# A change to a kernel

A Trainium2 kernel in raw Bass for eight cores. Each change is traced through the code before it is run; then its result is given, and at the end why.

## The reference

~~~python
import math
import jax, jax.numpy as jnp
from jax import lax
D_MODEL = 1024
BATCH = 8
SEQ = 2048
DEPTH = 2
N_A = max(1, DEPTH // 2)
N_B = DEPTH - N_A
D_CONV = D_MODEL
CONV_K = 3
N_HEADS = 16
HEAD_DIM = D_MODEL // N_HEADS
D_ATTN = N_HEADS * HEAD_DIM
Q_BLOCK = 128
EPS = 1e-6
def rmsnorm(x, g):
    xf = x.astype(jnp.float32)
    y = xf * lax.rsqrt(jnp.mean(xf * xf, axis=-1, keepdims=True) + EPS)
    return (y * g.astype(jnp.float32)).astype(x.dtype)
def modulation(c, w, b, n):
    m = jax.nn.silu(c) @ w + b
    return jnp.split(m, n, axis=-1)
def modulated_norm(x, g, shift, scale):
    return rmsnorm(x, g) * (1.0 + scale[:, None, :]) + shift[:, None, :]
def causal_dwconv(u, w):
    return lax.conv_general_dilated(
        u, w[:, None, :].astype(u.dtype), window_strides=(1,),
        padding=[(CONV_K - 1, 0)], dimension_numbers=("NWC", "WIO", "NWC"),
        feature_group_count=u.shape[-1])
def short_conv_layer(x, c, mod_w, mod_b, norm_g, w_in, conv_w, w_out):
    shift, scale, gate = modulation(c, mod_w, mod_b, 3)
    h = modulated_norm(x, norm_g, shift, scale)
    proj = h @ w_in
    b_gate, c_gate, u, z = jnp.split(proj, 4, axis=-1)
    y = b_gate * causal_dwconv(c_gate * u, conv_w)
    y = y * jax.nn.silu(z)
    return x + gate[:, None, :] * (y @ w_out)
def stick_breaking_attention(q, k, v):
    seq = q.shape[2]
    inv_sqrt_d = 1.0 / math.sqrt(q.shape[-1])
    outs = []
    for i in range(seq // Q_BLOCK):
        q0 = i * Q_BLOCK
        kend = q0 + Q_BLOCK
        qb = q[:, :, q0:kend].astype(jnp.float32)
        kb = k[:, :, :kend].astype(jnp.float32)
        vb = v[:, :, :kend]
        z = jnp.einsum('bhqd,bhkd->bhqk', qb, kb) * inv_sqrt_d
        qpos = q0 + jnp.arange(Q_BLOCK)[:, None]
        kpos = jnp.arange(kend)[None, :]
        mask = kpos < qpos
        log_beta = jax.nn.log_sigmoid(z)
        log_1m_beta = jnp.where(mask, log_beta - z, 0.0)
        suffix = lax.cumsum(log_1m_beta, axis=3, reverse=True) - log_1m_beta
        a = jnp.where(mask, jnp.exp(log_beta + suffix), 0.0)
        outs.append(jnp.einsum('bhqk,bhkd->bhqd', a.astype(vb.dtype), vb))
    return jnp.concatenate(outs, axis=2)
def split_heads(t):
    b, s, _ = t.shape
    return t.reshape(b, s, N_HEADS, HEAD_DIM).transpose(0, 2, 1, 3)
def stick_breaking_layer(x, c, k, v, mod_w, mod_b, norm_g, w_qz, w_out):
    shift, scale, gate = modulation(c, mod_w, mod_b, 3)
    h = modulated_norm(x, norm_g, shift, scale)
    proj = h @ w_qz
    q, z = jnp.split(proj, 2, axis=-1)
    o = stick_breaking_attention(split_heads(q), k, v)
    b, _, s, _ = o.shape
    o = o.transpose(0, 2, 1, 3).reshape(b, s, D_ATTN)
    o = o * jax.nn.silu(z)
    return x + gate[:, None, :] * (o @ w_out)
def setup_inputs(seed: int = 0) -> dict:
    key = jax.random.key(seed)
    ks = jax.random.split(key, 20)
    D = D_MODEL
    nrm = lambda k, shape, s: jax.random.normal(k, shape, jnp.float32) * s
    return {
        "x": nrm(ks[0], (BATCH, SEQ, D), 1.0),
        "c": nrm(ks[1], (BATCH, D), 1.0),
        "a_mod_w": nrm(ks[2], (N_A, D, 3 * D), 0.02),
        "a_mod_b": nrm(ks[3], (N_A, 3 * D), 0.01),
        "a_norm_g": 1.0 + nrm(ks[4], (N_A, D), 0.02),
        "a_w_in": nrm(ks[5], (N_A, D, 4 * D_CONV), D ** -0.5),
        "a_conv_w": nrm(ks[6], (N_A, CONV_K, D_CONV), CONV_K ** -0.5),
        "a_w_out": nrm(ks[7], (N_A, D_CONV, D), D_CONV ** -0.5),
        "kv_mod_w": nrm(ks[8], (D, 2 * D), 0.02),
        "kv_mod_b": nrm(ks[9], (2 * D,), 0.01),
        "kv_norm_g": 1.0 + nrm(ks[10], (D,), 0.02),
        "w_kv": nrm(ks[11], (D, 2 * D_ATTN), D ** -0.5),
        "b_mod_w": nrm(ks[12], (N_B, D, 3 * D), 0.02),
        "b_mod_b": nrm(ks[13], (N_B, 3 * D), 0.01),
        "b_norm_g": 1.0 + nrm(ks[14], (N_B, D), 0.02),
        "b_w_qz": nrm(ks[15], (N_B, D, 2 * D_ATTN), D ** -0.5),
        "b_w_out": nrm(ks[16], (N_B, D_ATTN, D), D_ATTN ** -0.5),
        "final_norm_g": 1.0 + nrm(ks[17], (D,), 0.02),
    }
def reference(x, c, a_mod_w, a_mod_b, a_norm_g, a_w_in, a_conv_w, a_w_out,
              kv_mod_w, kv_mod_b, kv_norm_g, w_kv,
              b_mod_w, b_mod_b, b_norm_g, b_w_qz, b_w_out, final_norm_g):
    k = v = None
    for layer in range(DEPTH):
        if layer < N_A:
            x = short_conv_layer(x, c, a_mod_w[layer], a_mod_b[layer], a_norm_g[layer],
                                 a_w_in[layer], a_conv_w[layer], a_w_out[layer])
        else:
            if layer == N_A:
                kv_shift, kv_scale = modulation(c, kv_mod_w, kv_mod_b, 2)
                hkv = modulated_norm(x, kv_norm_g, kv_shift, kv_scale)
                k_flat, v_flat = jnp.split(hkv @ w_kv, 2, axis=-1)
                k, v = split_heads(k_flat), split_heads(v_flat)
            j = layer - N_A
            x = stick_breaking_layer(x, c, k, v, b_mod_w[j], b_mod_b[j], b_norm_g[j],
                                     b_w_qz[j], b_w_out[j])
    return rmsnorm(x, final_norm_g)
~~~

## The kernel

This version passes the check below. Parts that the changes do not touch are left out, as marked.

~~~python
import contextlib
import numpy as np
import concourse.bass as bass
import concourse.mybir as mybir
from concourse.bass_utils import run_bass_kernel_spmd
F32 = mybir.dt.float32
BF16 = mybir.dt.bfloat16
AF = mybir.ActivationFunctionType
ALU = mybir.AluOpType
D = 1024
S = 2048
NB = 8
TT = 512
NTT = S // TT
EPS = 1e-6
NSTG = 6
RING = 4096
ARENA = 52336
NX, NL, NZG = 5, 3, 6
NY, NSQ = 14, 4
GMA, GMKV, GMB = 0, 8, 16
GORDER = [1, 2, 3, 0]
CHUNKS = list(range(8, 16)) + list(range(0, 8)) + list(range(16, 64))
REDUCES = {8: 4, 9: 4, 10: 4, 11: 4, 12: 3, 13: 3, 14: 3, 15: 2, 16: 4, 17: 3, 18: 3, 19: 3, 20: 4, 21: 4}
OUTS = {11: (0, 0, 3), 12: (0, 3, 6), 13: (0, 6, 8), 17: (1, 0, 3), 18: (1, 3, 6), 19: (1, 6, 8), 25: (2, 0, 3), 26: (2, 3, 6), 27: (2, 6, 8)}
NORMS = [(0, 0), (1, 0), (2, 0), (3, 0), (0, 1), (1, 1), (2, 1), (3, 1)]
SQUARES = {1: 3, 2: 11, 3: 15, 4: 18, 5: 21, 6: 28}
NORMALIZE = {7: 1, 15: 2, 22: 3}
POOL_NORMALIZE = {22: (4, 0, 3), 23: (4, 3, 6), 24: (4, 6, 8), 25: (5, 0, 3), 26: (5, 3, 6), 27: (5, 6, 8)}
def squares_in(k):
    return [(no, c) for no, k0 in SQUARES.items() for c in {0: (0, 1), 1: (2, 3, 4), 2: (5, 6, 7)}.get(k - k0, ())]
EMAX = 2.0 ** 31
ZMAX = 2.0 ** 60
class Task:
    def __init__(self, kind, jh, tt=0, jo=0, nsteps=1, bank=True, free_at=1, after=()):
        self.kind, self.jh, self.tt, self.jo = kind, jh, tt, jo
        self.nsteps, self.bank, self.free_at = nsteps, bank, free_at
        self.after, self.bankno = list(after), 7
        self.bank_free, self.at, self.done = None, {}, False
COUNTS = {
    ("prep", 0): ["prep", "prep"], ("prep", 1): ["b3", "b3", "b3"],
# ... lines 42 to 49 left out
FREED_BY = {"prep": "b3", "k": "kq", "q": "kq", "v": "vev", "z": "zb", "out": "xb", "fin": "ln"}
class Waits:
    def __init__(self, e):
        self.e, self.passed = e, {}
    def wait_ge(self, sem, value):
        if value > self.passed.get(sem.name, 0):
            self.passed[sem.name] = value
            self.e.wait_ge(sem, value)
def make_units():
    return [(jh, qt, b) for jh in range(8) for qt in range(4) for b in range(2 * qt + 1, -1, -1)]
class Plan:
    def __init__(self, units, counts):
# ... lines 62 to 66 left out
        self.queue, self.outs, self.inflight = [], [], []
# ... lines 68 to 73 left out
        for s in range(-4, n + 2):
# ... lines 75 to 89 left out
            if self.outs and self.outs[0][0] <= s:
                self.start(self.outs, s, self.early[s])
            self.advance(self.second[s])
            if self.queue and self.queue[0][0] <= s:
                self.start(self.queue, s, self.main[s])
            else:
                self.start(self.outs, s, self.main[s])
        where = self.main[n + 1]
        while self.queue or self.outs or self.inflight:
            self.start(self.outs, 10 ** 6, where)
            self.start(self.queue, 10 ** 6, where)
            self.advance(where)
    def add(self, ready, task):
        self.queue.append([ready, task])
        self.task[(task.kind, task.jh, task.tt)] = task
    def queue_pair(self, jh, ready):
        if jh == 0:
            self.add(ready, Task("prep", 0, nsteps=6))
        for tt in range(NTT):
            self.add(ready, Task("k", jh, tt, nsteps=2, after=[self.task[("prep", jh, 0)]] if tt == 0 else ()))
            self.add(ready, Task("q", jh, tt, nsteps=2))
            self.add(ready, Task("v", jh, tt, nsteps=2))
            self.add(ready, Task("z", jh, tt, nsteps=6))
        if jh + 2 < 8:
            self.add(ready, Task("load", jh + 2, bank=False))
        if jh + 1 < 8:
            self.add(ready, Task("prep", jh + 1, nsteps=6))
    def front_part(self):
        prep = self.queue.pop(0)[1]
        prep.bankno = 6
        for i in range(prep.nsteps):
            self.step(prep, i, self.front_prep)
        tasks = [t for _, t in self.queue if t.kind in "kqvz"]
        self.queue = [e for e in self.queue if e[1] not in tasks]
        sums = [Task("sum", 0, 3, jo, nsteps=4, bank=False) for jo in range(8)]
        norm = Task("norm", 0, 3, nsteps=3, bank=False)
        freed = {}
        begin = {i: [t] for i, t in enumerate(tasks[:12])}
        begin.update({14 + i: [t] for i, t in enumerate(tasks[12:])})
        for i in range(8):
            begin[i].append(sums[i])
        begin[11].append(norm)
        for i in range(24):
            self.advance(self.front)
            for t in begin.get(i, ()):
                if t.bank:
                    p = tasks.index(t)
                    t.bankno = (128 + p) % 6
                    t.bank_free = ("gemm", 128 + p - 6) if p < 6 else (FREED_BY[tasks[p - 6].kind], tasks[p - 6].at[FREED_BY[tasks[p - 6].kind]])
                self.step(t, 0, self.front)
                self.inflight.append([t, 1])
        assert not self.inflight
        self.bank_busy, self.freed = False, None
    def end_chain(self, s, jh, qt):
        if jh % 4 == 3:
            outs = [Task("out", jh // 4, qt, jo, nsteps=2) for jo in range(8)]
            self.outs += [[s + 1, t] for t in outs]
            if jh == 3 and qt == 3:
                self.outs.append([s + 1, Task("wo", 1, bank=False, after=outs)])
            if jh == 7:
                self.outs.append([s + 1, Task("fin", jh, qt, nsteps=8, free_at=4, after=outs)])
        if qt == 3 and jh + 2 < 8:
            self.queue_pair(jh + 2, s)
    def step(self, task, i, where):
        where.append((task, i))
        for name in COUNTS.get((task.kind, i), ()):
            self.cnt[name] = self.cnt.get(name, 0) + 1
            task.at[name] = self.cnt[name]
        if task.bank and i == task.free_at:
            self.freed = (FREED_BY[task.kind], task.at[FREED_BY[task.kind]])
            self.bank_busy = False
        if i == task.nsteps - 1:
            task.done = True
    def advance(self, where):
        for ent in list(self.inflight):
            self.step(ent[0], ent[1], where)
            ent[1] += 1
            if ent[0].done:
                self.inflight.remove(ent)
    def start(self, queue, s, where):
        while queue and queue[0][0] <= s:
            t = queue[0][1]
            if (t.bank and self.bank_busy) or any(not a.done for a in t.after):
                return
            queue.pop(0)
# ... lines 175 to 181 left out
    def ensure(self, keys, where):
        while not all(k in self.task and self.task[k].done for k in keys):
            self.advance(where)
            self.start(self.queue, 10 ** 6, where)
def b_is_last(unit):
    return unit[2] == 0
def build_nc():
    nc = bass.Bass("TRN2", target_bir_lowering=False, dynamic_dma_scratch_size=RING)
    dram = lambda name, shape, kind: nc.dram_tensor(name, shape, F32, kind=kind).ap()
# ... lines 191 to 197 left out
    wBo_d = dram("wBo", [8, 128, D], "ExternalInput")
    out_d = dram("outT", [128, 8, S], "ExternalOutput")
    st = contextlib.ExitStack()
    with st:
        sb = lambda name, shape, dt: st.enter_context(nc.sbuf_tensor(name, shape, dt))
# ... lines 203 to 208 left out
        wch = sb("wch_sb", [128, 2, 8, 512], BF16)
        wo = sb("wo_sb", [128, 2, D], BF16)
        cst = sb("cst_sb", [128, 3, 128], BF16)
        scratch = sb("scratch_sb", [128, ARENA], BF16)
        ps = st.enter_context(nc.psum_tensor("ps", [128, 8, 512], F32))
        def carver(at0=0):
            at = [at0]
            def carve(shape, dt):
                n = int(np.prod(shape))
                n16 = (n * (2 if dt == F32 else 1) + 15) // 16 * 16
                assert at[0] + n16 <= ARENA
                ap = scratch[:, at[0]:at[0] + n16]
                at[0] += n16
                if dt == F32:
                    ap = ap.bitcast(F32)
                ap = ap[:, 0:n]
                if len(shape) == 2:
                    ap = ap.rearrange("p (a b) -> p a b", a=shape[0])
                elif len(shape) == 3:
                    ap = ap.rearrange("p (a b c) -> p a b c", a=shape[0], b=shape[1])
                elif len(shape) == 4:
                    ap = ap.rearrange("p (a b c d) -> p a b c d", a=shape[0], b=shape[1], c=shape[2])
                return ap
            return carve
        cb_ = carver()
        zg = cb_([NZG, S], BF16)
        kT = cb_([2, S], BF16)
        qT = cb_([2, S], BF16)
        Vt = cb_([2, 16, 128], BF16)
        cb_ = carver(6 * S * 2)
        woB = cb_([2, D], BF16)
        mask = cb_([2, 256], BF16)
        Pb = cb_([2, 2, TT], BF16)
        cb_ = carver(6 * S * 2 + 6 * D)
        vbias = cb_([2, 128], F32)
        bias3 = cb_([2, 4], F32)
        nbz = cb_([2, 1], F32)
        ez = cb_([1, TT], F32)[:, 0, :]
        zb = cb_([1, TT], F32)[:, 0, :]
        Xb = cb_([NX, 2, 2, TT], BF16)
        DLb = cb_([NL, 2, TT], BF16)
        ca = carver()
        wchX = ca([6, 8, 512], BF16)
        woX = ca([6, D], BF16)
        crep = ca([1, D], F32)[:, 0, :]
        csb = ca([2, TT], F32)
        acc = csb
        szb = ca([2, TT], F32)
        bsb = ca([1, TT], F32)[:, 0, :]
        cu = ca([2, TT + 2], F32)
        carry = ca([8, 2], F32)
        bias4 = ca([8, 4], F32)
        yj = ca([NY, TT], BF16)
        sq = ca([NSQ, TT], BF16)
        rstd = ca([2, TT], F32)
        shbc = ca([8, 128], BF16)
        sqF = wch[:, 0, 0:3, :]
        rstdF = wch[:, 0, 4:8, :].rearrange("p a b -> p (a b)").bitcast(F32).rearrange("p (a b) -> p a b", a=2)
        WCH = lambda k: wch[:, k] if k < 2 else wchX[:, k - 2]
        WO = lambda k: wo[:, k] if k < 2 else woX[:, k - 2]
        buf_of = lambda i: i % NSTG if i < 36 else 4 + i % 2
        nth_of = [sum(buf_of(i2) == buf_of(i) for i2 in range(i + 1)) for i in range(64)]
        def stage(i):
            b = buf_of(i)
            if b < 4:
                return xT[:, 2 * b:2 * b + 2, 3 * TT:]
            return xn[:, 3, 4 * (b - 4):4 * (b - 3), :].rearrange("p a b -> p (a b)").bitcast(F32).rearrange("p (a b) -> p a b", a=2)
        WOB = lambda k: wo[:, k] if k < 2 else woB[:, k - 2]
        U, SL, ONES = cst[:, 0, :], cst[:, 1, :], cst[:, 2, :]
        tl = lambda t: slice(t * TT, (t + 1) * TT)
        sem = lambda name: st.enter_context(nc.semaphore(name))
        s_c, s_v = sem("s_c"), sem("s_v")
        s_x = [sem("s_x%d" % t) for t in range(NTT)]
        s_m = [sem("s_modin%d" % k) for k in range(NSTG)]
        s_w = [sem("s_w%d" % k) for k in range(8)]
        s_wo = [sem("s_wo%d" % k) for k in range(8)]
        s_wob = sem("s_wob")
        s_res = sem("s_res")
        s_cst, s_gate, s_nP, s_zc, s_zg = sem("s_cst"), sem("s_gate"), sem("s_nP"), sem("s_zc"), sem("s_zg")
        s_silc, s_sq, s_ln, s_rst = sem("s_silc"), sem("s_sq"), sem("s_ln"), sem("s_rst")
        s_csb, s_sz, s_bs, s_acc, s_halo, s_carry = (sem("s_" + k) for k in ("csb", "sz", "bs", "acc", "halo", "carry"))
        s_E, s_L, s_P = sem("s_E"), sem("s_L"), sem("s_P")
        s_kq, s_ez, s_zb, s_zl, s_zs = sem("s_kq"), sem("s_ez"), sem("s_zb"), sem("s_zl"), sem("s_zs")
        s_red, s_mod, s_der, s_nA, s_nB = sem("s_red"), sem("s_mod"), sem("s_der"), sem("s_nA"), sem("s_nB")
        s_zero, s_b4 = sem("s_zero"), sem("s_b4")
        s_cu, s_t1, s_t2, s_y, s_xa = sem("s_cu"), sem("s_t1"), sem("s_t2"), sem("s_y"), sem("s_xa")
        s_b3, s_fold, s_vev, s_xb, s_fx = sem("s_b3"), sem("s_fold"), sem("s_vev"), sem("s_xb"), sem("s_fx")
        s_min, s_M, s_F, s_T, s_D, s_A, s_oz = (sem("s_" + k) for k in ("min", "M", "F", "T", "D", "A", "oz"))
        s_st, s_prepA, s_g, s_oA = sem("s_st"), sem("s_prepA"), [sem("s_g%d" % g) for g in range(4)], sem("s_oA")
        s_prep, s_pj, s_out = sem("s_prep"), sem("s_pj"), sem("s_out")
        s_qk, s_m1, s_av = sem("s_qk"), sem("s_m1"), sem("s_av")
        freed_sem = {"b3": s_b3, "kq": s_kq, "vev": s_vev, "zb": s_zb, "xb": s_xb, "ln": s_ln}
        units = make_units()
        n = len(units)
        plan = Plan(units, {"sq": 64, "st": 64, "ln": 8, "rst": 8})
        c0_of = lambda u: max(0, 256 * (units[u][2] - 2 * units[u][1]))
        first = lambda u: units[u][2] == 2 * units[u][1] + 1
        last = lambda u: units[u][2] == 0
        masked = lambda u: units[u][2] >= 2 * units[u][1]
        m_upto = [0]
        for u in range(n):
            m_upto.append(m_upto[-1] + masked(u))
        gate = lambda jh, qt: zg[:, jh % NZG, tl(qt)]
        BG = ps[:, 7, :]
        bank = lambda t: ps[:, t.bankno, :]
        emptied = [s_csb, s_cu, s_sz, s_bs]
        def bank_emptied(w, no):
            if no >= 0:
                w.wait_ge(emptied[no % 4], no // 4 + 1)
        def normalized(w, tt):
            if tt < 2:
                w.wait_ge(s_nP, 8 * (tt + 1))
            else:
                w.wait_ge(s_nB, 8 * (tt - 1))
        def pool(e):
            w = Waits(e)
            e.memset(cst[:], 1.0).then_inc(s_cst, 1)
            w.wait_ge(s_cst, 1)
# ... lines 327 to 330 left out
            def load(src, j, dst, sem_w):
                for h in range(2):
                    e.dma_start(out=dst[:, 4 * h:4 * h + 4, :], in_=src[j, :, 4 * h:4 * h + 4, :]).then_inc(sem_w, 16)
# ... lines 334 to 341 left out
            for k in range(32):
# ... lines 343 to 345 left out
                if k in POOL_NORMALIZE:
                    no, c0, c1 = POOL_NORMALIZE[k]
                    tt = NORMS[no][0]
                    w.wait_ge(s_rst, no + 1)
                    w.wait_ge(s_g[3], 8 * (tt + 1))
                    w.wait_ge(s_xa, 8 * (tt + 1))
                    for c in range(c0, c1):
                        e.tensor_tensor(out=xn[:, tt, c, :], in0=xT[:, c, tl(tt)], in1=rstd[:, no % 2, :], op=ALU.mult).then_inc(s_nP, 1)
                if k in (25, 26):
                    w.wait_ge(s_g[3], k)
                    load(wB_d, k - 25, wch[:, k - 25], s_w[k - 25])
            def part(items):
                for t, i in items:
                    if t.kind == "load":
                        buf = t.jh % 2
                        w.wait_ge(s_pj, 16 * (t.jh - 1))
                        load(wB_d, t.jh, wch[:, buf], s_w[buf])
                    elif t.kind == "wo":
                        w.wait_ge(s_out, 32)
                        for j in range(4):
                            e.dma_start(out=WOB(j), in_=wBo_d[4 + j]).then_inc(s_wob, 16)
                    elif t.kind == "z" and i == 2:
                        w.wait_ge(s_ez, t.at["ez"])
                        e.tensor_scalar(out=ez, in0=ez, scalar1=ZMAX, scalar2=None, op0=ALU.min).then_inc(s_zc, 1)
                    elif t.kind == "z" and i == 5:
                        w.wait_ge(s_zb, t.at["zb"])
                        w.wait_ge(s_zs, t.at["zs"])
                        if t.jh >= NZG:
                            w.wait_ge(s_out, 8 * (t.tt + 1))
                        e.tensor_tensor(out=gate(t.jh, t.tt), in0=zb, in1=ez, op=ALU.mult).then_inc(s_zg, 1)
            part(plan.front)
            w.wait_ge(s_oA, 32)
            e.memset(mask, 1.0).then_inc(s_cst, 1)
            w.wait_ge(s_cst, 4)
            e.affine_select(out=mask, in_=mask, pattern=[[-1, 2], [1, 256]], compare_op=ALU.is_gt, fill=0.0, base=0,
                            channel_multiplier=-2).then_inc(s_cst, 1)
            for j in range(4):
                e.dma_start(out=WOB(j), in_=wBo_d[j]).then_inc(s_wob, 16)
            for s in range(-4, n + 2):
                part(plan.first[s])
                part(plan.early[s])
                part(plan.second[s])
                part(plan.main[s])
        def sync(e):
            w = Waits(e)
            def x_in(t):
                e.dma_start(out=xT[:, :, tl(t)], in_=xT_d[:, :, tl(t)]).then_inc(s_x[t], 16)
            e.dma_start(out=crep[:], in_=crep_d).then_inc(s_c, 16)
            e.dma_start(out=vecs[:], in_=vecs_d).then_inc(s_v, 16)
# ... lines 395 to 412 left out
            for s in range(-4, n + 2):
                for t, i in plan.first[s] + plan.second[s] + plan.main[s]:
                    if t.kind == "fin" and i == 7:
                        w.wait_ge(s_fx, t.at["fx"])
                        e.dma_start(out=out_d[:, :, tl(t.tt)], in_=xT[:, :, tl(t.tt)]).then_inc(s_res, 16)
            w.wait_ge(s_res, 16 * NTT)
        def tensor(e):
            w = Waits(e)
            def stats(no, cs, src):
                for c in cs:
                    w.wait_ge(s_sq, 8 * no + c + 1)
                    if c == 0 and no > 0:
                        w.wait_ge(s_ln, no)
                    e.matmul(ps[:, 7, :], lhsT=ONES, rhs=src[:, c % src.shape[1], :], start=(c == 0), stop=(c == 7)).then_inc(s_st, 1)
            def out_a(tt, jo):
                w.wait_ge(s_y, 8 * (tt + 1))
                if tt == 0 and jo == 0:
# ... lines 430 to 434 left out
                if 8 * tt + jo > 0:
                    w.wait_ge(s_xa, 8 * tt + jo)
                for j in range(8):
                    i = e.matmul(ps[:, 6, :], lhsT=WO(j)[:, jo * 128:(jo + 1) * 128], rhs=yj[:, (8 * tt + j) % NY, :], start=(j == 0), stop=(j == 7))
                i.then_inc(s_oA, 1)
            def prep_a(j):
                w.wait_ge(s_w[j], 32)
                w.wait_ge(s_der, 2)
                if j > 0:
                    w.wait_ge(s_b4, j)
                for g in range(4):
                    for kc in range(8):
                        i = e.matmul(ps[:, 6, g:g + 1], lhsT=WCH(j)[:, kc, g * 128:(g + 1) * 128], rhs=derb[:, kc:kc + 1],
                                     start=(kc == 0), stop=(kc == 7))
                i.then_inc(s_prepA, 1)
            def bank_free(t):
                if t.kind == "prep" and t.jh == 0:
                    w.wait_ge(s_xa, 24)
                elif t.bank_free is not None and t.bank_free[0] == "gemm":
                    bank_emptied(w, t.bank_free[1])
                elif t.bank_free is not None:
                    w.wait_ge(freed_sem[t.bank_free[0]], t.bank_free[1])
                else:
                    w.wait_ge(s_ln, 8)
            def part(items):
                for t, i in items:
                    buf = t.jh % 2
                    if i == 0 and t.bank:
                        bank_free(t)
                    if t.kind == "prep" and i == 0:
                        w.wait_ge(s_w[buf], 32 * (t.jh // 2 + 2))
                        w.wait_ge(s_der, 14)
                        for g in range(4):
                            for kc in range(8):
                                m = e.matmul(bank(t)[:, g:g + 1], lhsT=wch[:, buf, kc, g * 128:(g + 1) * 128],
                                             rhs=derb[:, (8 if g < 2 else 16) + kc:(8 if g < 2 else 16) + kc + 1],
                                             start=(kc == 0), stop=(kc == 7))
                        m.then_inc(s_prep, 1)
                        for kc in range(8):
                            m = e.matmul(bank(t)[:, 128:256], lhsT=shbc[:, kc, :], rhs=wch[:, buf, kc, 128:256], start=(kc == 0), stop=(kc == 7))
                        m.then_inc(s_prep, 1)
                    elif t.kind in ("k", "q", "z") and i == 0:
                        g = {"k": 0, "q": 2, "z": 3}[t.kind]
                        w.wait_ge(s_fold, 16 * (t.jh + 1))
                        normalized(w, t.tt)
                        for kc in range(8):
                            m = e.matmul(bank(t), lhsT=wch[:, buf, kc, g * 128:(g + 1) * 128], rhs=xn[:, t.tt, kc, :],
                                         start=(kc == 0), stop=(kc == 7))
                        m.then_inc(s_pj, 1)
                    elif t.kind == "v" and i == 0:
                        w.wait_ge(s_fold, 16 * (t.jh + 1))
                        normalized(w, t.tt)
                        for ii in range(4):
                            k0 = (ii // 2) * 256 + ii % 2
                            for kc in range(8):
                                m = e.matmul(bank(t)[:, ii * 128:(ii + 1) * 128], lhsT=xn[:, t.tt, kc, k0:k0 + 255:2],
                                             rhs=wch[:, buf, kc, 128:256], start=(kc == 0), stop=(kc == 7))
                        m.then_inc(s_pj, 1)
                    elif t.kind == "out" and i == 0:
                        w.wait_ge(s_wob, 64 * (t.jh + 1))
                        w.wait_ge(s_oz, 4 * (4 * t.jh + 3) + t.tt + 1)
                        for j in range(4):
                            m = e.matmul(bank(t), lhsT=WOB(j)[:, t.jo * 128:(t.jo + 1) * 128], rhs=gate(4 * t.jh + j, t.tt),
                                         start=(j == 0), stop=(j == 3))
                        m.then_inc(s_out, 1)
                    elif t.kind == "fin" and i in (1, 2, 3):
                        stats(8 + t.tt, {1: (0, 1, 2), 2: (3, 4, 5), 3: (6, 7)}[i], sqF)
                    elif t.kind == "sum" and i == 0:
                        out_a(3, t.jo)
                    elif t.kind == "sum" and i == 3:
                        stats(7, [t.jo], sq)
            w.wait_ge(s_cst, 3)
            stats(0, range(8), sq)
            for k in range(32):
                tt, j = k // 8, k % 8
                sums = squares_in(k - 1)
                outs = list(range(*OUTS[k][1:])) if k in OUTS else []
                if 1 <= k < 8:
                    prep_a(j)
# ... lines 514 to 536 left out
            for s in range(-4, n + 2):
# ... lines 538 to 556 left out
                if 0 <= u < n:
                    jh, qt, b = units[u]
                    if first(u) and plan.chain_of[u] > 0:
                        w.wait_ge(s_oz, plan.chain_of[u])
                    w.wait_ge(s_A, u + 1)
                    w.wait_ge(s_vev, 4 * jh + b // 2 + 1)
# ... lines 563 to 569 left out
                for par in range(2):
                    if 0 <= u < n:
                        jh, qt, b = units[u]
                        w.wait_ge(s_kq, 8 * jh + 2 * max(b // 2, qt) + 2)
                        if u > 0:
                            w.wait_ge(s_E, 2 * u - 1 + par)
# ... lines 576 to 583 left out
        def scalar(e):
            w = Waits(e)
            def squares(no, cs, dst):
                ring = dst.shape[1]
                tt, behind = NORMS[no] if no < 8 else (no - 8, 1)
                for c in cs:
                    if 8 * no + c >= ring:
                        w.wait_ge(s_st, 8 * no + c + 1 - ring if c >= ring else 8 * no)
                    if behind and no < 8:
                        w.wait_ge(s_xa, 8 * tt + c + 1)
                    e.activation(out=dst[:, c % ring, :], in_=xT[:, c, tl(tt)], func=AF.Square).then_inc(s_sq, 1)
            def rsqrt(no, r):
                w.wait_ge(s_st, 8 * (no + 1))
                if 2 <= no < 6:
                    w.wait_ge(s_nA, 8 * (no - 1))
                elif 6 <= no < 8:
                    w.wait_ge(s_nP, 8 * (no - 5))
                e.activation(out=r, in_=BG, func=AF.Ln, scale=1.0 / D, bias=EPS).then_inc(s_ln, 1)
                w.wait_ge(s_ln, no + 1)
                e.activation(out=r, in_=r, func=AF.Exp, scale=-0.5).then_inc(s_rst, 1)
# ... lines 604 to 641 left out
            def part(items):
                for t, i in items:
                    buf = t.jh % 2
                    if t.kind in ("k", "q") and i == 1:
                        g, dst = (0, kT) if t.kind == "k" else (2, qT)
                        w.wait_ge(s_pj, t.at["pj"])
                        w.wait_ge(s_b3, 3 * t.jh + 1)
                        if t.jh >= 2:
                            w.wait_ge(s_qk, 40 * (t.jh - 1))
                        e.activation(out=dst[:, buf, tl(t.tt)], in_=bank(t), func=AF.Identity, bias=bias3[:, buf, g:g + 1],
                                     scale=1.0).then_inc(s_kq, 1)
                    elif t.kind == "z" and i == 1:
                        w.wait_ge(s_pj, t.at["pj"])
                        w.wait_ge(s_b3, 3 * t.jh + 2)
                        if t.at["ez"] > 1:
                            w.wait_ge(s_zg, t.at["ez"] - 1)
                        e.activation(out=ez, in_=bank(t), func=AF.Exp, scale=-1.0, bias=nbz[:, buf, :]).then_inc(s_ez, 1)
                        e.activation(out=zb, in_=bank(t), func=AF.Identity, bias=bias3[:, buf, 3:4], scale=1.0).then_inc(s_zb, 1)
                    elif t.kind == "z" and i == 3:
                        w.wait_ge(s_zc, t.at["zc"])
                        e.activation(out=ez, in_=ez, func=AF.Ln, bias=1.0, scale=1.0).then_inc(s_zl, 1)
                    elif t.kind == "z" and i == 4:
                        w.wait_ge(s_zl, t.at["zl"])
                        e.activation(out=ez, in_=ez, func=AF.Exp, scale=-1.0).then_inc(s_zs, 1)
                    elif t.kind == "sum" and i == 2:
                        squares(7, [t.jo], sq)
                    elif t.kind == "norm" and i == 0:
                        rsqrt(7, rstd[:, 1, :])
                    elif t.kind == "fin":
                        if i == 0:
                            w.wait_ge(s_pj, 128)
                            w.wait_ge(s_xb, 32 + 8 * (t.tt + 1))
                            squares(8 + t.tt, (0, 1, 2), sqF)
                        elif i == 1:
                            squares(8 + t.tt, (3, 4, 5), sqF)
                        elif i == 2:
                            squares(8 + t.tt, (6, 7), sqF)
                        elif i == 4:
                            if t.tt >= 2:
                                w.wait_ge(s_fx, 8 * (t.tt - 1))
                            rsqrt(8 + t.tt, rstdF[:, t.tt % 2, :])
            part(plan.front)
            for s in range(-4, n + 2):
                u = s
                if 0 <= u < n:
                    c0 = c0_of(u)
                    w.wait_ge(s_m1, u + 1)
                    if u >= 2:
                        w.wait_ge(s_A, u - 1)
                    e.activation(out=Pb[:, u % 2, :, c0:TT], in_=ps[:, 4:6, c0:TT], func=AF.Exp, scale=-1.0).then_inc(s_P, 1)
                u = s + 1
                if 0 <= u < n:
                    c0 = c0_of(u)
                    w.wait_ge(s_D, u + 1)
                    e.activation(out=DLb[:, u % NL, :, c0:TT], in_=DLb[:, u % NL, :, c0:TT], func=AF.Ln, bias=1.0, scale=1.0).then_inc(s_L, 1)
                part(plan.first[s])
                part(plan.early[s])
                u = s + 3
                for par in range(2):
                    if 0 <= u < n:
                        c0 = c0_of(u)
                        w.wait_ge(s_qk, 2 * u + par + 1)
                        if u >= NX:
                            w.wait_ge(s_av, u - NX + 1)
                        e.activation(out=Xb[:, u % NX, par, :, c0:TT], in_=ps[:, 2 * par:2 * par + 2, c0:TT], func=AF.Exp,
                                     scale=0.125).then_inc(s_E, 1)
                part(plan.second[s])
                part(plan.main[s])
        def vector(e):
            w = Waits(e)
            reduced = [0]
            def reduce_mod(count):
                for i in range(reduced[0], reduced[0] + count):
                    if i == 0:
                        w.wait_ge(s_silc, 1)
                    w.wait_ge(s_m[buf_of(i)], 16 * nth_of[i])
                    e.scalar_tensor_tensor(out=stage(i), in0=stage(i), scalar=1.0, in1=crep.rearrange("p (a b) -> p a b", a=2),
                                           op0=ALU.mult, op1=ALU.mult, accum_out=mod[:, CHUNKS[i]:CHUNKS[i] + 1]).then_inc(s_red, 1)
                reduced[0] += count
            def add_bias(g0, g1):
                w.wait_ge(s_red, reduced[0])
                w.wait_ge(s_v, 16)
                e.tensor_tensor(out=mod[:, 8 * g0:8 * g1], in0=mod[:, 8 * g0:8 * g1], in1=vecs[:, 8 * g0:8 * g1], op=ALU.add).then_inc(s_mod, 1)
            def gmod(dst, scale_col, which):
                e.scalar_tensor_tensor(out=der[:, dst:dst + 8], in0=mod[:, scale_col:scale_col + 8], scalar=1.0,
                                       in1=vecs[:, 64 + 8 * which:72 + 8 * which], op0=ALU.add, op1=ALU.mult).then_inc(s_der, 1)
            def shift16(dst, shift_col):
                e.tensor_copy(out=derb[:, dst:dst + 8], in_=mod[:, shift_col:shift_col + 8]).then_inc(s_der, 1)
            def normalize_a(no, cs):
                tt = NORMS[no][0]
                w.wait_ge(s_rst, no + 1)
                w.wait_ge(s_der, 1)
                for c in cs:
                    e.scalar_tensor_tensor(out=xn[:, tt, c, :], in0=xT[:, c, tl(tt)], scalar=der[:, GMA + c:GMA + c + 1],
                                           in1=rstd[:, no % 2, :], op0=ALU.mult, op1=ALU.mult).then_inc(s_nA, 1)
            def normalize_b(no, cs):
                tt = NORMS[no][0]
                w.wait_ge(s_rst, no + 1)
                w.wait_ge(s_g[3], 8 * (tt + 1))
                w.wait_ge(s_xa, 8 * (tt + 1))
                for c in cs:
                    e.tensor_tensor(out=xn[:, tt, c, :], in0=xT[:, c, tl(tt)], in1=rstd[:, no % 2, :], op=ALU.mult).then_inc(s_nB, 1)
            def add_a(tt, jo):
                w.wait_ge(s_oA, 8 * tt + jo + 1)
                if not tt and not jo:
                    w.wait_ge(s_mod, 3)
                e.scalar_tensor_tensor(out=xT[:, jo, tl(tt)], in0=ps[:, 6, :], scalar=mod[:, 16 + jo:17 + jo],
                                       in1=xT[:, jo, tl(tt)], op0=ALU.mult, op1=ALU.add).then_inc(s_xa, 1)
            def part(items):
                for t, i in items:
                    buf = t.jh % 2
                    if t.kind == "prep" and i == 1:
                        w.wait_ge(s_prep, 2 * t.jh + 2)
                        if t.jh >= 2:
                            w.wait_ge(s_kq, 8 * (t.jh - 1))
                            w.wait_ge(s_zb, 4 * (t.jh - 1))
                            w.wait_ge(s_vev, 4 * (t.jh - 1))
                        e.tensor_copy(out=bias3[:, buf, :], in_=bank(t)[:, 0:4]).then_inc(s_b3, 1)
                        w.wait_ge(s_b3, 3 * t.jh + 1)
                        e.tensor_scalar(out=nbz[:, buf, :], in0=bias3[:, buf, 3:4], scalar1=-1.0, scalar2=None, op0=ALU.mult).then_inc(s_b3, 1)
                        e.tensor_copy(out=vbias[:, buf, :], in_=bank(t)[:, 128:256]).then_inc(s_b3, 1)
                    elif t.kind == "prep" and i in (2, 3, 4, 5):
                        w.wait_ge(s_prep, 2 * t.jh + 2)
                        for (c0, c1, gm) in ((0, 256, GMKV), (256, 512, GMB)):
                            for kc in (2 * i - 4, 2 * i - 3):
                                e.tensor_scalar(out=wch[:, buf, kc, c0:c1], in0=wch[:, buf, kc, c0:c1], scalar1=der[:, gm + kc:gm + kc + 1],
                                                scalar2=None, op0=ALU.mult).then_inc(s_fold, 1)
                    elif t.kind == "v" and i == 1:
                        w.wait_ge(s_pj, t.at["pj"])
                        w.wait_ge(s_b3, 3 * t.jh + 3)
                        if t.jh >= 2:
                            w.wait_ge(s_av, 20 * (t.jh - 1))
                        e.tensor_tensor(out=Vt[:, buf, 4 * t.tt:4 * t.tt + 4, :], in0=bank(t).rearrange("p (a b) -> p a b", a=4),
                                        in1=vbias[:, buf, None, :].to_broadcast([128, 4, 128]), op=ALU.add).then_inc(s_vev, 1)
                    elif t.kind == "sum" and i == 1:
                        add_a(3, t.jo)
                    elif t.kind == "norm" and i in (1, 2):
                        normalize_b(7, range(4 * i - 4, 4 * i))
                    elif t.kind == "out" and i == 1:
                        w.wait_ge(s_out, t.at["out"])
                        if t.jh > 0:
                            w.wait_ge(s_xb, 8 * t.tt + t.jo + 1)
                        e.scalar_tensor_tensor(out=xT[:, t.jo, tl(t.tt)], in0=bank(t), scalar=mod[:, 56 + t.jo:57 + t.jo],
                                               in1=xT[:, t.jo, tl(t.tt)], op0=ALU.mult, op1=ALU.add).then_inc(s_xb, 1)
                    elif t.kind == "fin" and i in (5, 6, 7):
                        w.wait_ge(s_rst, t.at["rst"])
                        for c in {5: (0, 1, 2), 6: (3, 4, 5), 7: (6, 7)}[i]:
                            w.wait_ge(s_sq, 8 * (9 + t.tt))
                            e.scalar_tensor_tensor(out=xT[:, c, tl(t.tt)], in0=xT[:, c, tl(t.tt)], scalar=vecs[:, 88 + c:89 + c],
                                                   in1=rstdF[:, t.tt % 2, :], op0=ALU.mult, op1=ALU.mult).then_inc(s_fx, 1)
            e.memset(carry, 0.0).then_inc(s_zero, 1)
            reduce_mod(8)
            add_bias(1, 2)
            w.wait_ge(s_mod, 1)
            gmod(GMA, 8, 0)
            w.wait_ge(s_x[0], 16)
            normalize_a(0, range(8))
# ... lines 799 to 802 left out
            for k in range(32):
                tt, j, r = k // 8, k % 8, k % 2
                w0, w1 = vecs[:, 96 + j:97 + j], vecs[:, 104 + j:105 + j]
                adds = list(range(*OUTS[k][1:])) if k in OUTS else []
                norm = list(range(8)) if k in NORMALIZE else []
                more = REDUCES.get(k, 0)
                def between(last=False):
                    if adds:
                        add_a(OUTS[k][0], adds.pop(0))
                    if norm:
                        if NORMALIZE[k] == 3:
                            w.wait_ge(s_red, 64)
                        normalize_a(NORMALIZE[k], norm[:3])
                        del norm[:3]
                    reduce_mod((more + 1) // 2 if last else more // 2)
# ... lines 818 to 830 left out
                e.scalar_tensor_tensor(out=cu[:, r, 2:TT + 2], in0=ps[:, (4 * k + 1) % 6, :], scalar=bias4[:, j, 2:3], in1=csb[:, r, :],
                                       op0=ALU.add, op1=ALU.mult).then_inc(s_cu, 1)
                between()
                w.wait_ge(s_acc, k + 1)
                w.wait_ge(s_cu, k + 1)
                w.wait_ge(s_halo, k + 1)
                e.scalar_tensor_tensor(out=acc[:, r, :], in0=cu[:, r, 1:TT + 1], scalar=w1, in1=acc[:, r, :], op0=ALU.mult,
                                       op1=ALU.add).then_inc(s_t1, 1)
                if adds or norm:
                    more, kept = 0, more
# ... lines 841 to 843 left out
                e.scalar_tensor_tensor(out=acc[:, r, :], in0=cu[:, r, 0:TT], scalar=w0, in1=acc[:, r, :], op0=ALU.mult,
                                       op1=ALU.add).then_inc(s_t2, 1)
                between(True)
                w.wait_ge(s_t2, k + 1)
# ... lines 848 to 865 left out
            for s in range(-4, n + 2):
                u = s + 2
                pair = 0 <= u < n
                if pair:
                    c0 = c0_of(u)
                    X, F = Xb[:, u % NX, :, :, c0:TT], DLb[:, u % NL, :, c0:TT]
# ... lines 872 to 877 left out
                if pair:
                    w.wait_ge(s_min, u + 1)
                    if masked(u):
                        Xd = Xb[:, u % NX, :, :, c0:c0 + 256]
                        e.tensor_tensor(out=Xd, in0=Xd, in1=mask[:, :, None, :].to_broadcast([128, 2, 2, 256]), op=ALU.mult).then_inc(s_M, 1)
                        w.wait_ge(s_M, m_upto[u + 1])
                    e.tensor_scalar(out=F, in0=X[:, 0], scalar1=1.0, scalar2=None, op0=ALU.add).then_inc(s_F, 1)
                if 0 <= s < n:
                    c0s = c0_of(s)
# ... lines 887 to 895 left out
                if pair:
                    w.wait_ge(s_T, u + 1)
                    e.tensor_tensor(out=F, in0=X[:, 1], in1=X[:, 0], op=ALU.add).then_inc(s_D, 1)
                u = s - 1
                if 0 <= u < n and last(u):
                    jh, qt, b = units[u]
                    w.wait_ge(s_av, u + 1)
                    w.wait_ge(s_zg, 4 * jh + qt + 1)
                    e.tensor_tensor(out=gate(jh, qt), in0=ps[:, 6, :], in1=gate(jh, qt), op=ALU.mult).then_inc(s_oz, 1)
        with nc.Block() as block:
            block.tensor(tensor)
# ... lines 907 to 952 left out
~~~

## The check

Each version is built for the chip and then run in the instruction-level simulator with its race detector on. The run must end, and the outputs must be finite and agree with the reference within bounds. A version can fail by a data race, a semaphore race, a deadlock, NaN or inf, wrong values, a read of memory that it has not written, or a refusal by the build. The simulator fills memory that was never written with NaN and refuses most reads of bytes that still belong to an earlier tile.

## Change 1, to the kernel above

~~~diff
--- before.py
+++ after.py
@@ -16,7 +16,7 @@
 NSTG = 6
 RING = 4096
 ARENA = 52336
-NX, NL, NZG = 5, 3, 6
+NX, NL, NZG = 5, 3, 8
 NY, NSQ = 14, 4
 GMA, GMKV, GMB = 0, 8, 16
 GORDER = [1, 2, 3, 0]
@@ -112,6 +112,8 @@
             self.add(ready, Task("z", jh, tt, nsteps=6))
         if jh + 2 < 8:
             self.add(ready, Task("load", jh + 2, bank=False))
+        elif jh == 6:
+            self.add(ready, Task("wo", jh, bank=False))
         if jh + 1 < 8:
             self.add(ready, Task("prep", jh + 1, nsteps=6))
     def front_part(self):
@@ -141,13 +143,10 @@
         assert not self.inflight
         self.bank_busy, self.freed = False, None
     def end_chain(self, s, jh, qt):
-        if jh % 4 == 3:
-            outs = [Task("out", jh // 4, qt, jo, nsteps=2) for jo in range(8)]
+        if jh == 7:
+            outs = [Task("out", jh, qt, jo, nsteps=2) for jo in range(8)]
             self.outs += [[s + 1, t] for t in outs]
-            if jh == 3 and qt == 3:
-                self.outs.append([s + 1, Task("wo", 1, bank=False, after=outs)])
-            if jh == 7:
-                self.outs.append([s + 1, Task("fin", jh, qt, nsteps=8, free_at=4, after=outs)])
+            self.outs.append([s + 1, Task("fin", jh, qt, nsteps=8, free_at=4, after=outs)])
         if qt == 3 and jh + 2 < 8:
             self.queue_pair(jh + 2, s)
     def step(self, task, i, where):
@@ -231,14 +230,11 @@
                 return ap
             return carve
         cb_ = carver()
-        zg = cb_([NZG, S], BF16)
         kT = cb_([2, S], BF16)
         qT = cb_([2, S], BF16)
         Vt = cb_([2, 16, 128], BF16)
-        cb_ = carver(6 * S * 2)
+        zg = cb_([NZG, S], BF16)
         woB = cb_([2, D], BF16)
-        mask = cb_([2, 256], BF16)
-        Pb = cb_([2, 2, TT], BF16)
         cb_ = carver(6 * S * 2 + 6 * D)
         vbias = cb_([2, 128], F32)
         bias3 = cb_([2, 4], F32)
@@ -247,6 +243,8 @@
         zb = cb_([1, TT], F32)[:, 0, :]
         Xb = cb_([NX, 2, 2, TT], BF16)
         DLb = cb_([NL, 2, TT], BF16)
+        mask = cb_([2, 256], BF16)
+        Pb = cb_([2, 2, TT], BF16)
         ca = carver()
         wchX = ca([6, 8, 512], BF16)
         woX = ca([6, D], BF16)
@@ -262,8 +260,8 @@
         sq = ca([NSQ, TT], BF16)
         rstd = ca([2, TT], F32)
         shbc = ca([8, 128], BF16)
-        sqF = wch[:, 0, 0:3, :]
-        rstdF = wch[:, 0, 4:8, :].rearrange("p a b -> p (a b)").bitcast(F32).rearrange("p (a b) -> p a b", a=2)
+        sqF = wch[:, 1, 0:3, :]
+        rstdF = wch[:, 1, 4:8, :].rearrange("p a b -> p (a b)").bitcast(F32).rearrange("p (a b) -> p a b", a=2)
         WCH = lambda k: wch[:, k] if k < 2 else wchX[:, k - 2]
         WO = lambda k: wo[:, k] if k < 2 else woX[:, k - 2]
         buf_of = lambda i: i % NSTG if i < 36 else 4 + i % 2
@@ -273,7 +271,7 @@
             if b < 4:
                 return xT[:, 2 * b:2 * b + 2, 3 * TT:]
             return xn[:, 3, 4 * (b - 4):4 * (b - 3), :].rearrange("p a b -> p (a b)").bitcast(F32).rearrange("p (a b) -> p a b", a=2)
-        WOB = lambda k: wo[:, k] if k < 2 else woB[:, k - 2]
+        WOB = lambda k: wo[:, k] if k < 2 else woB[:, k - 2] if k < 4 else wch[:, 0, 2 * k - 8:2 * k - 6, :].rearrange("p a b -> p (a b)")
         U, SL, ONES = cst[:, 0, :], cst[:, 1, :], cst[:, 2, :]
         tl = lambda t: slice(t * TT, (t + 1) * TT)
         sem = lambda name: st.enter_context(nc.semaphore(name))
@@ -308,7 +306,7 @@
         m_upto = [0]
         for u in range(n):
             m_upto.append(m_upto[-1] + masked(u))
-        gate = lambda jh, qt: zg[:, jh % NZG, tl(qt)]
+        gate = lambda jh, qt: zg[:, jh, tl(qt)]
         BG = ps[:, 7, :]
         bank = lambda t: ps[:, t.bankno, :]
         emptied = [s_csb, s_cu, s_sz, s_bs]
@@ -361,7 +359,7 @@
                         w.wait_ge(s_pj, 16 * (t.jh - 1))
                         load(wB_d, t.jh, wch[:, buf], s_w[buf])
                     elif t.kind == "wo":
-                        w.wait_ge(s_out, 32)
+                        w.wait_ge(s_pj, 16 * 7)
                         for j in range(4):
                             e.dma_start(out=WOB(j), in_=wBo_d[4 + j]).then_inc(s_wob, 16)
                     elif t.kind == "z" and i == 2:
@@ -370,8 +368,6 @@
                     elif t.kind == "z" and i == 5:
                         w.wait_ge(s_zb, t.at["zb"])
                         w.wait_ge(s_zs, t.at["zs"])
-                        if t.jh >= NZG:
-                            w.wait_ge(s_out, 8 * (t.tt + 1))
                         e.tensor_tensor(out=gate(t.jh, t.tt), in0=zb, in1=ez, op=ALU.mult).then_inc(s_zg, 1)
             part(plan.front)
             w.wait_ge(s_oA, 32)
@@ -491,11 +487,11 @@
                                              rhs=wch[:, buf, kc, 128:256], start=(kc == 0), stop=(kc == 7))
                         m.then_inc(s_pj, 1)
                     elif t.kind == "out" and i == 0:
-                        w.wait_ge(s_wob, 64 * (t.jh + 1))
-                        w.wait_ge(s_oz, 4 * (4 * t.jh + 3) + t.tt + 1)
-                        for j in range(4):
-                            m = e.matmul(bank(t), lhsT=WOB(j)[:, t.jo * 128:(t.jo + 1) * 128], rhs=gate(4 * t.jh + j, t.tt),
-                                         start=(j == 0), stop=(j == 3))
+                        w.wait_ge(s_wob, 128)
+                        w.wait_ge(s_oz, 4 * 7 + t.tt + 1)
+                        for j in range(8):
+                            m = e.matmul(bank(t), lhsT=WOB(j)[:, t.jo * 128:(t.jo + 1) * 128], rhs=gate(j, t.tt),
+                                         start=(j == 0), stop=(j == 7))
                         m.then_inc(s_out, 1)
                     elif t.kind == "fin" and i in (1, 2, 3):
                         stats(8 + t.tt, {1: (0, 1, 2), 2: (3, 4, 5), 3: (6, 7)}[i], sqF)
@@ -670,7 +666,7 @@
                     elif t.kind == "fin":
                         if i == 0:
                             w.wait_ge(s_pj, 128)
-                            w.wait_ge(s_xb, 32 + 8 * (t.tt + 1))
+                            w.wait_ge(s_xb, 8 * (t.tt + 1))
                             squares(8 + t.tt, (0, 1, 2), sqF)
                         elif i == 1:
                             squares(8 + t.tt, (3, 4, 5), sqF)
@@ -779,8 +775,6 @@
                         normalize_b(7, range(4 * i - 4, 4 * i))
                     elif t.kind == "out" and i == 1:
                         w.wait_ge(s_out, t.at["out"])
-                        if t.jh > 0:
-                            w.wait_ge(s_xb, 8 * t.tt + t.jo + 1)
                         e.scalar_tensor_tensor(out=xT[:, t.jo, tl(t.tt)], in0=bank(t), scalar=mod[:, 56 + t.jo:57 + t.jo],
                                                in1=xT[:, t.jo, tl(t.tt)], op0=ALU.mult, op1=ALU.add).then_inc(s_xb, 1)
                     elif t.kind == "fin" and i in (5, 6, 7):
~~~

### Trace

1. The diff, hunk by hunk.
   - `NZG` 6 to 8: one zg slot per `jh`.
   - `queue_pair`: a `wo` task is queued at `jh == 6`, after its z tasks.
   - `end_chain`: outs exist only for `jh == 7`; the old `wo` task is gone.
   - Arena: kT, qT, Vt first, then zg and woB; mask and Pb move behind DLb.
   - `sqF`, `rstdF`: from wch buffer 0 to buffer 1.
   - `WOB(k)`: k of 4 to 7 maps into wch buffer 0.
   - `gate`: index `jh`, no modulo.
   - Pool `wo`: wait changes from `s_out` 32 to `s_pj` 112. The DMA line is context.
   - Pool z step 5: `s_out` wait removed.
   - Tensor `out`: waits `s_wob` 128 and `s_oz` 28+tt+1; eight matmuls.
   - Scalar `fin`: `s_xb` 8*(tt+1). Vector `out`: `s_xb` wait removed.

2. Arena sums, in bf16 elements.
   - kT 0–4096, qT to 8192, Vt to 12288, zg 8*2048 to 28672, woB to 30720. The next carver starts at 24576+6144 = 30720, so they meet exactly.
   - vbias to 31232, bias3 to 31248, nbz to 31264, ez to 32288, zb to 33312, Xb to 43552, DLb to 46624, mask to 47136, Pb to 49184. The limit is 52336, so it fits.

3. Front-phase overlaps. There wchX is 0–24576, woX to 30720, yj 40048–47216, sq to 49264, rstd to 51312, shbc to 52336.
   - Does mask overwrite live yj (slots 12 and 13)? Pool has `w.wait_ge(s_oA, 32)` before the memset, so all 32 `out_a` groups have read yj. Closed.
   - Does Pb overwrite live sq or yj? Scalar writes Pb after `rsqrt(7, ...)`, which waits `s_st` 64. TensorE matmuls complete in program order, as the Trainium skill's TensorE page states, so those reads are finished. Closed. rstd starts at 49264, beyond Pb.

4. kT, qT, Vt and zg over wchX. Slot 0 of zg is 12288–14336, inside `wchX[3]`, that is WCH(5). Its write follows `s_zb`, which follows scalar's `s_pj` wait, and that matmul is behind every gemm in TensorE order. kT and qT (`s_pj` on scalar) and Vt (`s_pj` on vector) have the same cover. Slots 6 and 7 lie in woX 24576–28672; Pool writes them after its own `s_oA` 32 wait. The first woB DMAs (28672–30720) also follow that wait. These aliases are ordered.

5. Removed waits. With eight slots no gate is reused, so z step 5 loses only a reuse guard. In `out` step 1, each xT piece is now updated once, so the `s_xb` self-wait has no earlier update to guard. Counts: 8 outs per qt, hence `s_xb` 8, 16, 24, 32, matching `8 * (t.tt + 1)`. `s_oz` for jh 7 is 4*7+qt+1, from 29 to 32, matching 32 chains.

6. Can the new `wo` wait hang Pool? `s_pj` 112 needs 16 projections for each of jh 0 to 6. The task stands where `load` stands in other pairs; for jh 5, `load` 7 waits 16*6 = 96, the same relation. z(6,3) step 0 needs a bank freed by `zb` of z(6,2) if its bank follows; between successive z tasks lie k, q and v, each holding the background bank for its steps, so the z step 5 needed for `s_zg` precedes. No cycle appears in the printed lines; part of `start` is left out.

7. `sqF` and `rstdF` in buffer 1. Its last user is jh 7. `fin` step 0 waits `s_pj` 128, all projections, before scalar writes. Pieces 0:3 and 4:8 are disjoint. Closed.

8. WOB(4..7): k=4 gives `wch[:, 0, 0:2, :]`, k=7 gives 6:8, each 1024 elements after the rearrange. The shape agrees with `[128, D]`. Who writes the output weights there before `out` reads them?
   - Pool's first batch: `e.dma_start(out=WOB(j), in_=wBo_d[j])`, j 0..3, into wo[0], wo[1], woB[0], woB[1].
   - Pool's second batch: `for j in range(4): e.dma_start(out=WOB(j), in_=wBo_d[4 + j])`. Its destination is still `WOB(j)`, not index 4+j.
   - So WOB(4..7) receives no output weight. It holds jh 6's folded projection weights, finite, last written by `s_fold` steps.
   - WOB(0..3) ends with blocks 4 to 7, if the second batch lands last.
   The `out` loop `for j in range(8)` therefore pairs gates 0–3 with the wrong blocks and gates 4–7 with projection weights. Values are certainly wrong.

9. Is the second batch ordered after the first? Both write the same bytes, for instance `wo[:, 0]`. Earlier the `wo` task waited `s_out` 32; those outs had waited `s_wob` 64, so the chain proved the first batch landed and was read. Now Pool waits only `s_pj` 112. Projection matmuls wait `s_fold`, `xn` semaphores and bank releases; none of the printed lines makes them wait on `s_wob`. The only printed `s_wob` wait is 128 in `out`, reached after both batches. So nothing orders the first batch's completion before the second batch's writes. The Trainium skill's DMA page says that two DMAs on the same queue or engine are not ordered in their writes, and that the completion semaphore is the available order. This is a write-write race on WOB(0..3).

10. Is there a semaphore race on `s_wob`? 8 DMAs of 16 give 128, and the only wait demands all of it, so no partial total can satisfy it. It closes. The tensor reads of wch buffer 0 as WOB(4..7) follow the folds through `s_fold`, so those reads are neither unwritten nor racing.

11. Weighing. Two consequences come from one stale destination: the unordered double write of WOB(0..3), met when the second batch is issued near the end of jh 6, and wrong values, seen at the output comparison. Wrong values are certain even if the detector treats one Pool queue as ordered. The race is met earlier in the run and rests on the absence of any `s_wob` wait between the batches. The forecast is a data race first, with wrong values as the alternative.

Verdict before the run: it fails with a data race (chance of passing: 2 in 100).

### Result

The version gave wrong values.

~~~text
output 0 (8, 2048, 1024): relative error 2.853e-01 (under 2e-2 is asked for); farthest at (2, 1731, 674): 2.423868179321289 for -2.1140077114105225
~~~

## Trying a fix

Step 8 names the fault: the second batch keeps `WOB(j)` for `wBo_d[4 + j]`, so all eight blocks in `out` are wrong, which gives relative error 2.853e-01 against 2e-2. The destination must be `WOB(4 + j)`; that also removes the double write of step 9.

~~~diff
--- before.py
+++ after.py
@@ -362,5 +362,5 @@
                         w.wait_ge(s_pj, 16 * 7)
                         for j in range(4):
-                            e.dma_start(out=WOB(j), in_=wBo_d[4 + j]).then_inc(s_wob, 16)
+                            e.dma_start(out=WOB(4 + j), in_=wBo_d[4 + j]).then_inc(s_wob, 16)
                     elif t.kind == "z" and i == 2:
                         w.wait_ge(s_ez, t.at["ez"])
~~~

Each `WOB(k)` then holds block k, and the batches write disjoint bytes. The new writes reach wch buffer 0: `s_pj` 112 comes after the jh 6 folds and every read of that buffer, and jh 7 and `sqF` use buffer 1. The `out` matmuls wait for `s_wob` 128, all eight DMAs. A second value fault hidden by the first is the remaining risk, and a small one. Chance of passing: 94 in 100.

The patched version passed the check.

The run confirms that `WOB(4 + j)` makes the values agree; the patched version was not run on a chip. The patch cures the fault: each block has its own bytes. It adds no wait, gives up no overlap and keeps the whole change. The run does not test step 9's claim about the double write, since that write is gone. The printed lines show no other fill to mend.

## Why change 1 failed

The rule comes from the code: a reader that walks eight resident buffers needs each filled under the name that it reads. `s_wob` counts copies and says nothing of their destinations, so it let `out` proceed.

In the kernel before the change the same line was right. There the `wo` task followed the first outs, waited `s_out` 32, and the second half's outs read `WOB(j)` for j 0 to 3. A chip would compute the same wrong sums (not run).

The trace in hindsight. Step 8 found the cause; step 9 and the ranking in step 11 spoiled the forecast. Step 9 said that "nothing orders the first batch's completion before the second batch's writes", because the only printed wait on `s_wob` is in `out`. It did not follow later DMAs.

`load(wB_d, t.jh, ...)` for pair 6 is issued by Pool after the first batch. Tensor's prep 6 waits `s_w[0]` at 32 * (3 + 2) = 160; `s_fold` and then `s_pj` 112 lead back to Pool. The Trainium skill's DMA page states that on the GPSIMD path all 16 engines post an increment, each landing only after that engine's earlier writes. The full count therefore proves that the first batch landed, so the claimed race is closed.

The page's warning that data writes alone are unordered was applied without this part. In the patched version the second batch does not write the first batch's bytes. The arena sums in steps 2 and 3 recount correctly.

To carry over. When a buffer that was refilled becomes several resident buffers, match every fill's destination index with the index its reader uses. Before calling two DMA writes from the GPSIMD queue unordered, look for a later DMA from that queue whose full semaphore count is waited for in between.
